# A change to a kernel

A Trainium2 kernel in raw Bass. Each change is traced through the code before it is run; then its result is given, and at the end why.

## The inputs

From the reference program:

~~~python
D_MODEL = 1024
BATCH = 1
SEQ = 256
DEPTH = 1
LRU_HEADS = 8
LRU_WIDTH = D_MODEL // 2
LRU_HEAD_DIM = LRU_WIDTH // LRU_HEADS
LRU_CONV = 4
LRU_C = 8.0
ATTN_HEADS = 8
ATTN_WIDTH = D_MODEL // 2
HEAD_DIM = ATTN_WIDTH // ATTN_HEADS
MIX_WIDTH = LRU_WIDTH + ATTN_WIDTH
IN_WIDTH = 2 * LRU_WIDTH + 3 * ATTN_WIDTH
MOBA_BLOCK = 256
MOBA_TOPK = 3
Q_CHUNK = 32
D_FF = 2816
FFN_CONV = 3
EPS = 1e-6
kernel_name = 'hybrid_rglru_moba_convffn'
_drawn_inputs = setup_inputs
def setup_inputs(seed: int = 0) -> dict:
    key = jax.random.key(seed)
    ks = jax.random.split(key, 24)
    f32 = jnp.float32
    def nrm(k, shape, scale):
        return jax.random.normal(k, shape, f32) * scale
    def gain(k, n):
        return 1.0 + 0.05 * jax.random.normal(k, (DEPTH, n), f32)
    u = jax.random.uniform(ks[11], (DEPTH, LRU_WIDTH), f32, 0.9, 0.999)
    a_base = u ** (1.0 / LRU_C)
    return {
        'x': nrm(ks[0], (BATCH, SEQ, D_MODEL), 1.0),
        'mix_norm_g': gain(ks[1], D_MODEL),
        'w_in': nrm(ks[2], (DEPTH, D_MODEL, IN_WIDTH), D_MODEL ** -0.5),
        'lru_conv_w': nrm(ks[3], (DEPTH, LRU_CONV, LRU_WIDTH), LRU_CONV ** -0.5),
        'lru_conv_b': nrm(ks[4], (DEPTH, LRU_WIDTH), 0.02),
        'lru_w_a': nrm(ks[5], (DEPTH, LRU_HEADS, LRU_HEAD_DIM, LRU_HEAD_DIM), LRU_HEAD_DIM ** -0.5),
        'lru_b_a': nrm(ks[6], (DEPTH, LRU_WIDTH), 0.02),
        'lru_w_i': nrm(ks[7], (DEPTH, LRU_HEADS, LRU_HEAD_DIM, LRU_HEAD_DIM), LRU_HEAD_DIM ** -0.5),
        'lru_b_i': nrm(ks[8], (DEPTH, LRU_WIDTH), 0.02),
        'lru_lambda': jnp.log(a_base) - jnp.log1p(-a_base),
        'q_norm_g': gain(ks[9], HEAD_DIM),
        'k_norm_g': gain(ks[10], HEAD_DIM),
        'lru_out_g': gain(ks[12], LRU_WIDTH),
        'attn_out_g': gain(ks[13], ATTN_WIDTH),
        'w_out': nrm(ks[14], (DEPTH, MIX_WIDTH, D_MODEL), MIX_WIDTH ** -0.5),
        'ffn_norm_g': gain(ks[15], D_MODEL),
        'w_up': nrm(ks[16], (DEPTH, D_MODEL, 2 * D_FF), D_MODEL ** -0.5),
        'ffn_conv_w': nrm(ks[17], (DEPTH, FFN_CONV, 2 * D_FF), FFN_CONV ** -0.5),
        'ffn_conv_b': nrm(ks[18], (DEPTH, 2 * D_FF), 0.02),
        'w_down': nrm(ks[19], (DEPTH, D_FF, D_MODEL), D_FF ** -0.5),
    }
def setup_inputs(seed=0):
    import zlib
    import numpy as np
    out = dict(_drawn_inputs(seed))
    spreads = {}
    factors = {'lru_b_a': 21.553, 'lru_b_i': 8.0, 'ffn_conv_b': 4.836}
    for name, (base, spread) in spreads.items():
        noise = np.random.default_rng([zlib.crc32(name.encode()), seed]).standard_normal(out[name].shape)
        drawn = base * np.exp(spread * noise) if base else spread * noise
        out[name] = jnp.asarray(drawn.astype(out[name].dtype))
    for name, factor in factors.items():
        out[name] = (out[name] * factor).astype(out[name].dtype)
    return out
~~~

## The kernel

This version passes the check below. Parts that the changes do not touch are left out, as marked.

~~~python
from contextlib import ExitStack
import concourse.bass as bass
from concourse import mybir
F32 = mybir.dt.float32
F32R = mybir.dt.float32r
ACT = mybir.ActivationFunctionType
ALU = mybir.AluOpType
AX_X = mybir.AxisListType.X
P = 128
HALF = P // 2
D_MODEL = 1024
SEQ = 256
LRU_WIDTH = 512
LRU_HEADS = 8
LRU_HEAD_DIM = LRU_WIDTH // LRU_HEADS
# ... lines 16 to 19 left out
HEAD_DIM = ATTN_WIDTH // HEADS
# ... lines 21 to 23 left out
KC = D_MODEL // P
TT = SEQ // P
LC = LRU_WIDTH // P
STEPS = D_FF // P
UNIT = 1024
RAW = 6
RING = 6
# ... lines 31 to 34 left out
KEYS = [P, 2 * P]
KEY_AT = [0, P]
SCORES = sum(KEYS)
U_Q, U_K, U_X, U_Y, U_V, U_O = 0, 4, 8, 12, 16, 20
VECTOR_HI = (1, 0, 2, 17, 18, 20, 21, 19, 22)
VECTOR_AHEAD = (20, 21, 22)
U_FFN = 28
LOOP_STEPS = 4
# ... lines 43 to 46 left out
U_LAST = U_FFN + 3 * STEPS - 1
UNITS = U_LAST + 1
DMAS = UNITS // 2
assert LRU_WIDTH == ATTN_WIDTH
assert (STEPS - 2) % LOOP_STEPS == 0 and LOOP_UNITS % RING == 0 and LOOP_UNITS == 2 * RAW and UNITS % 2 == 0
def up_units(s):
    at = U_FFN + max(3 * s - 1, 0)
    return at, at + 1
def down_unit(s):
    return U_LAST if s == STEPS - 1 else U_FFN + 3 * s + 4
CONSUMED = list(range(U_FFN))
# ... lines 58 to 67 left out
MIX_G, CONV_W, CONV_B, B_A, B_I, LAMBDA = 0, 8, 24, 28, 32, 36
LRU_G, ATTN_G, FFN_G, Q_G, K_G = 40, 44, 48, 56, 57
FFN_W, FFN_B = 58, 58 + FFN_CONV * 2 * STEPS
N_PAR = FFN_B + 2 * STEPS
def build_layer(nc, x, stream, params, gates, out):
    with ExitStack() as ctx:
        def sb(name, shape, dt=F32):
            return ctx.enter_context(nc.sbuf_tensor(name, shape, dt))
        def sem(name):
            return ctx.enter_context(nc.semaphore(name))
        bank = [ctx.enter_context(nc.psum_tensor(f"bank{b}", [P, 512], F32)) for b in range(8)]
        raw = [sb(f"raw{r}", [P, 2 * UNIT]) for r in range(RAW)]
        w_hi = [sb(f"w_hi{r}", [P, UNIT], F32R) for r in range(RING)]
        w_lo = [sb(f"w_lo{r}", [P, UNIT], F32R) for r in range(RING)]
# ... lines 82 to 84 left out
        mix_hi = sb("mix_hi", [P, KC, SEQ], F32R)
        mix_lo = sb("mix_lo", [P, KC, SEQ], F32R)
# ... lines 87 to 100 left out
        ident = sb("ident", [P, P])
        ones = sb("ones", [P, P])
        par = sb("par", [P, N_PAR])
        mix_g = sb("mix_g", [P, KC])
        small = sb("small", [P, 208])
# ... lines 106 to 109 left out
        probs = [tile[:, at:at + SCORES] for tile, at in prob_home]
# ... lines 111 to 113 left out
        prod = [gate_i[:, j, :] for j in range(2)]
        cross = [[tanh_a[:, 2 * which + j, :] for j in range(2)] for which in range(2)]
        joined = [[ygate[:, 2 * which + j, :] for j in range(2)] for which in range(2)]
        w_gate = p_T[:, 4:8, :].rearrange("p h s -> p (h s)")[:, 0:2 * LC * P].rearrange(
            "p (g c j) -> p g c j", g=2, c=LC)
        x_norm = [flat(decay), flat(gate_i)]
        h_plain = xc
        sq_tok = flat(p_T)[:, 2560:3072]
        y_sq, a_sq = flat(xc), flat(q_T)
        y_pairs, y_sq_sum = flat(gate_r)[:, 0:512], gate_r[:, 2, :]
        a_pairs, a_sq_sum = flat(k_T)[:, 0:512], k_T[:, 2, :]
        eps = small[:, 0:1]
        x_ss, x_rms, x_rstd = small[:, 2:4], small[:, 4:6], small[:, 6:8]
        lam_u, lam_z, lam_z2, lam_s, log_c = (small[:, 8 + 4 * j:12 + 4 * j] for j in range(5))
        row_sum = small[:, 28:44].rearrange("p (h m) -> p h m", m=TT)
        neg_max = small[:, 44:60].rearrange("p (h m) -> p h m", m=TT)
        row_rec = small[:, 60:76].rearrange("p (h m) -> p h m", m=TT)
        q_scale = small[:, 76:80]
        out_rms, out_rstd = small[:, 80:84], small[:, 84:88]
        y_rstd, a_rstd = out_rstd[:, 0:TT], out_rstd[:, TT:2 * TT]
        f_ss, f_sum, f_rms, f_rstd = small[:, 200:205], small[:, 94:96], small[:, 96:98], small[:, 98:100]
        lam_p = small[:, 100:104]
        x_part, x_mean = small[:, 206:207], small[:, 207:208]
        warm_out = small[:, 1:2]
        qk_ss, qk_rms, qk_rstd = (small[:, 104 + 32 * j:136 + 32 * j].rearrange("p (g h) -> p g h", h=HEADS)
                                  for j in range(3))
        raw_landed = [sem(f"raw_landed{r}") for r in range(RAW)]
        x_landed = [sem(f"x_landed{m}") for m in range(TT)]
        par_landed, gain_landed = sem("par_landed"), sem("gain_landed")
        gates_landed = sem("gates_landed")
        out_stored = sem("out_stored")
        hi_done, lo_done, unit_used = sem("hi_done"), sem("lo_done"), sem("unit_used")
        ones_done, consts = sem("ones_done"), sem("consts")
        dist_done = sem("dist_done")
        warm, x_normed = sem("warm"), [sem(f"x_normed{m}") for m in range(TT)]
        plain_done = sem("plain_done")
        x_sq, x_mean_done = sem("x_sq"), sem("x_mean_done")
        own_hi, q_scale_done, f_added = sem("own_hi"), sem("q_scale_done"), sem("f_added")
        x_rms_done, x_rec = sem("x_rms_done"), sem("x_rec")
        xT, hT_hi, hT_lo = [sem(f"xT{m}") for m in range(TT)], sem("hT_hi"), sem("hT_lo")
        conv_base, conv_done = sem("conv_base"), sem("conv_done")
        gates_done, gates_read = sem("gates_done"), sem("gates_read")
        lam_exp, log_c_done = sem("lam_exp"), sem("log_c_done")
        decay_done, a2_done, one_m_a2, root_done = sem("decay_done"), sem("a2_done"), sem("one_m_a2"), sem("root_done")
        lru_in, scan_done = sem("lru_in"), sem("scan_done")
        ygate_done, y_done, y_sq_done, y_chunks = sem("ygate_done"), sem("y_done"), sem("y_sq_done"), sem("y_chunks")
        y_hi, wy_done = sem("y_hi"), sem("wy_done")
        mix_ready = sem("mix_ready")
        out_rec, y_added = sem("out_rec"), sem("y_added")
        qk_sq, qk_sum, qk_rms_done, qk_norm = sem("qk_sq"), sem("qk_sum"), sem("qk_rms_done"), sem("qk_norm")
        qkT, qkT_read = sem("qkT"), sem("qkT_read")
        v_half, v_ready = sem("v_half"), sem("v_ready")
        scores, shifted, probs_done = sem("scores"), sem("shifted"), sem("probs_done")
        row_rec_done, probs_scaled = sem("row_rec_done"), sem("probs_scaled")
        vector_scaled = sem("vector_scaled")
        pT, pT_read = sem("pT"), sem("pT_read")
        o_done, a_sq_done, a_chunks, out_sum, out_rms_done, a_hi = (
            sem("o_done"), sem("a_sq_done"), sem("a_chunks"), sem("out_sum"), sem("out_rms_done"), sem("a_hi"))
        wout_done, x2_done, f_sq, f_rms_done, f_rec, f_normed = (
            sem("wout_done"), sem("x2_done"), sem("f_sq"), sem("f_rms_done"), sem("f_rec"), sem("f_normed"))
        fT, fT_hi, fT_lo = sem("fT"), sem("fT_hi"), sem("fT_lo")
        up_base, conv_g_done, conv_v_done, gelu_done, act_ready = (
            sem("up_base"), sem("conv_g_done"), sem("conv_v_done"), sem("gelu_done"), sem("act_ready"))
        tap_g, tap_v, prod_done, act_hi_done = sem("tap_g"), sem("tap_v"), sem("prod_done"), sem("act_hi_done")
        cross_out, joined_g, joined_v = sem("cross_out"), sem("joined_g"), sem("joined_v")
        chain = sem("chain")
        pool_chain = sem("pool_chain")
        down_done, final = sem("down_done"), sem("final")
        last_added = sem("last_added")
        def raw_unit(u):
            return raw[(u // 2) % RAW][:, UNIT * (u % 2):UNIT * (u % 2 + 1)]
        def by_chunk(tile):
            return tile[:, :].rearrange("p (kc n) -> p kc n", kc=KC)
        def up_bank(s, which):
            return bank[(0, 1, 6, 7)[2 * (s % 2) + which]]
        Q_ACC, K_ACC, X_ACC = bank[0:2], bank[2:4], bank[4:8]
        Y_ACC, V_ACC = bank[2:4], bank[4:6]
        QK_T = bank[0:4]
        S_BANK, P_BANK = (*bank[0:4], *bank[0:2], *bank[4:6]), (*bank[6:8], *bank[0:2])
# ... lines 193 to 198 stand in the diff
        DOWN = (bank[4], bank[5], bank[2], bank[3])
        END_PIECES = ((0, slice(0, 512), DOWN[0][:, 0:512]), (0, slice(512, 1024), DOWN[1][:, 0:512]),
                      (1, slice(0, 512), DOWN[2][:, 0:512]), (1, slice(512, 768), DOWN[3][:, 0:256]),
                      (1, slice(768, 1024), bank[1][:, 0:256]))
        def hi_count(u):
            return u + 1 - sum(v <= u for v in VECTOR_HI)
        def lo_count(u):
            return LO_UNITS.index(u) + 1 if u in LO_UNITS else u + 1
        def x_at(m, kc):
            tile, at = (bank[2 + kc % 4], kc // 4) if m == 0 else (bank[6 + kc // 4], kc % 4)
            return tile[:, P * at:P * (at + 1)]
        GATE_ORDER = (0, 2, 1, 3)
        def gate_acc(g, c):
            at = SEQ * (1 - c // 2)
            return X_ACC[2 * (c % 2) + g][:, at:at + SEQ]
        def f_at(m, kc):
            return bank[((2, 3, 6, 4), (2, 3, 4, 5))[m][kc % 4]][:, P * (kc // 4):P * (kc // 4 + 1)]
        def a_at(c):
            return A_ACC[c // 2][:, SEQ * (c % 2):SEQ * (c % 2 + 1)]
# ... lines 218 to 221 left out
        block = ctx.enter_context(nc.Block())
        @block.sync
        def _(sp):
# ... lines 225 to 247 left out
            for i, (m, cols, _) in enumerate(END_PIECES):
                sp.wait_ge(final, i + 1)
                sp.dma_start(out_t[m][:, cols], x_tok[:, m, cols]).then_inc(out_stored, 16)
            sp.wait_ge(out_stored, 16 * len(END_PIECES))
        @block.gpsimd
        def _(pool):
            pool.dma_start(mix_g[:, :], params[:, MIX_G:MIX_G + KC]).then_inc(gain_landed, 16)
            pool.memset(eps, EPS).then_inc(consts, 1)
            pool.wait_ge(ones_done, 1)
            pool.affine_select(out=ident[:, :], in_=ones[:, :], compare_op=ALU.is_equal, fill=0.0, base=0,
# ... lines 258 to 273 left out
            for h in range(POOL_HEADS):
                pool.wait_ge(row_rec_done, h // 2 + 1)
                for m in range(TT):
                    part = probs[h][:, KEY_AT[m]:KEY_AT[m] + KEYS[m]]
                    pool.tensor_scalar(part, part, row_rec[:, h, m:m + 1], None, ALU.mult).then_inc(probs_scaled, 1)
        @block.scalar
        def _(act):
            def hi(u, it=None):
                act.wait_ge(raw_landed[(u // 2) % RAW], at_pass(it, 16, 16 * (u // 2 // RAW + 1)))
                if u >= RING:
                    act.wait_ge(unit_used, at_pass(it, LOOP_UNITS, USED[u - RING]))
                act.activation(w_hi[u % RING][:, :], raw_unit(u), ACT.Copy).then_inc(hi_done, 1)
            def his(*units):
                for u in units:
                    hi(u)
            act.wait_ge(consts, 1)
            act.activation(warm_out, eps, ACT.Sqrt).then_inc(warm, 1)
            def x_square(m, cols):
                act.wait_ge(x_landed[m], 16)
                act.activation(flat(ygate)[:, cols], x_tok[:, m, cols], ACT.Square,
                               accum_out=x_ss[:, m:m + 1]).then_inc(x_sq, 1)
            def x_root(m, bias):
                act.wait_ge(x_sq, m + 1)
                act.activation(x_rms[:, m:m + 1], x_ss[:, m:m + 1], ACT.Sqrt, bias=bias,
                               scale=1.0 / D_MODEL).then_inc(x_rms_done, 1)
            def x_scale(m):
                act.wait_ge(x_rec, m + 1)
                act.activation(x_norm[m][:, 0:F_CUT], x_tok[:, m, 0:F_CUT], ACT.Copy,
                               scale=x_rstd[:, m:m + 1]).then_inc(x_normed[m], 1)
            def x_ready(m, kc):
                act.wait_ge(xT[m], kc % 4 + 1 if m == 0 else kc // 4 + 1)
            def plain(kc):
                x_ready(0, kc)
                act.activation(h_plain[:, kc, 0:P], x_at(0, kc), ACT.Copy,
                               scale=mix_g[:, kc:kc + 1]).then_inc(plain_done, 1)
            def h_part(m, kc):
                x_ready(m, kc)
                if m == 0 and kc >= 6:
                    act.wait_ge(hT_lo, LO_ORDER.index((0, kc - 4)) + 1)
                act.activation(h_hi[:, kc, P * m:P * (m + 1)], x_at(m, kc), ACT.Copy,
                               scale=mix_g[:, kc:kc + 1]).then_inc(hT_hi, 1)
            def plain_hi(kc):
                act.wait_ge(plain_done, 2)
                act.activation(h_hi[:, kc, 0:P], h_plain[:, kc, 0:P], ACT.Copy).then_inc(hT_hi, 1)
            x_square(0, slice(512, 1024))
# ... lines 319 to 326 left out
            x_square(1, slice(0, 1024))
            x_root(1, eps)
            x_scale(1)
            for at in HI_ORDER[2:14]:
                h_part(*at)
            plain_hi(0)
            plain_hi(1)
            his(3)
            his(4, 5, 6, 7, 8)
            act.wait_ge(par_landed, 16)
            def squares(g, acc, last_unit):
# ... lines 338 to 340 left out
                act.activation(sq_tok, acc[:, :], ACT.Square).then_inc(qk_sq, 1)
            def roots(g):
                act.wait_ge(qk_sum, g + TT)
                act.activation(qk_rms[:, g:g + TT, :], qk_ss[:, g:g + TT, :], ACT.Sqrt, bias=eps,
                               scale=1.0 / HEAD_DIM).then_inc(qk_rms_done, 1)
            def conv_first(c):
                act.wait_ge(unit_used, U_X + c + 1)
                w3 = CONV_W + (LRU_CONV - 1) * LC + c
                act.activation(xc[:, c, :], X_ACC[c][:, 0:SEQ], ACT.Identity, bias=par[:, CONV_B + c:CONV_B + c + 1],
                               scale=par[:, w3:w3 + 1]).then_inc(conv_base, 1)
            def exps(h):
                act.wait_ge(shifted, h + 1)
                for m in range(TT):
                    part = slice(KEY_AT[m], KEY_AT[m] + KEYS[m])
                    act.activation(probs[h][:, part], probs[h][:, part], ACT.Exp, scale=-1.0,
                                   bias=neg_max[:, h, m:m + 1],
                                   accum_out=row_sum[:, h, m:m + 1]).then_inc(probs_done, 1)
            def p_out(h):
                act.wait_ge(pT, h + 1)
                act.activation(p_T[:, h, :], P_BANK[h % 4][:, 0:SCORES], ACT.Copy).then_inc(pT_read, 1)
            squares(0, Q_ACC[0], U_K - 1)
            squares(1, Q_ACC[1], U_K - 1)
            roots(0)
            his(9, 10, 11)
            squares(2, K_ACC[0], U_X - 1)
            squares(3, K_ACC[1], U_X - 1)
            roots(2)
            his(12, 13)
# ... lines 369 to 371 left out
            for c in range(LC):
                act.wait_ge(qkT, c + 1)
                act.activation(q_T[:, c, :], QK_T[c][:, 0:SEQ], ACT.Copy, scale=q_scale[:, c:c + 1])
                act.activation(k_T[:, c, :], QK_T[c][:, SEQ:2 * SEQ], ACT.Copy,
                               scale=par[:, K_G:K_G + 1]).then_inc(qkT_read, 1)
            his(14)
# ... lines 378 to 380 left out
            act.activation(lam_u, lam_z, ACT.Exp, scale=-1.0).then_inc(lam_exp, 1)
# ... lines 382 to 386 left out
            his(15, 16)
            for n, c in enumerate(GATE_ORDER):
                act.wait_ge(gates_done, 2 * (n // 2) + 2)
                act.activation(gate_r[:, c, :], gate_acc(0, c), ACT.Sigmoid, bias=par[:, B_A + c:B_A + c + 1])
                for rows, swapped in ((slice(0, HALF), slice(HALF, P)), (slice(HALF, P), slice(0, HALF))):
                    ins = act.activation(gate_i[rows, c, :], gate_acc(1, c)[swapped, :], ACT.Sigmoid,
                                         bias=par[rows, B_I + c:B_I + c + 1])
# ... lines 394 to 396 left out
            for c in range(LC):
                act.activation(decay[:, c, :], gate_r[:, c, :], ACT.Exp, scale=log_c[:, c:c + 1])
                act.activation(tanh_a[:, c, :], gate_r[:, c, :], ACT.Tanh,
                               scale=log_c[:, c:c + 1]).then_inc(decay_done, 1)
# ... lines 401 to 406 left out
            act.activation(flat(tanh_a), flat(tanh_a), ACT.Sqrt, scale=-1.0).then_inc(root_done, 1)
# ... lines 408 to 413 left out
            def y_to_hi(c):
                act.activation(mix_hi[:, c, :], ygate[:, c, :], ACT.Copy,
                               scale=par[:, LRU_G + c:LRU_G + c + 1]).then_inc(y_hi, 1)
            def v_out(m):
                if m == 0:
                    act.wait_ge(v_half, 1)
                else:
                    act.wait_ge(unit_used, U_O)
                act.activation(v_tok[:, m, :], V_ACC[m][:, :], ACT.Copy).then_inc(v_ready, 1)
            v_out(0)
            v_out(1)
            act.wait_ge(y_done, 1)
            y_to_hi(0)
            y_to_hi(1)
            act.activation(y_sq, flat(ygate), ACT.Square).then_inc(y_sq_done, 1)
            y_to_hi(2)
            y_to_hi(3)
            his(23)
            for j in range(2):
                act.wait_ge(o_done, j + 1)
                act.activation(a_sq[:, 512 * j:512 * (j + 1)], A_ACC[j][:, :], ACT.Square).then_inc(a_sq_done, 1)
# ... lines 435 to 444 stand in the diff
                if i:
                    act.wait_ge(f_sq, i)
                act.activation(sq_tok[:, 0:cols.stop - cols.start], x_tok[:, m, cols], ACT.Square,
                               accum_out=f_ss[:, i:i + 1]).then_inc(f_sq, 1)
            def f_norm(m):
                last = (1, len(A_PIECES) - 1)[m]
                act.wait_ge(f_added, (1, 3)[m])
                act.wait_ge(f_sq, last + 1)
                act.activation(f_rms[:, m:m + 1], f_ss[:, last:last + 1], ACT.Sqrt, bias=f_sum[:, m:m + 1],
                               scale=1.0 / D_MODEL).then_inc(f_rms_done, 1)
                act.wait_ge(f_rec, m + 1)
                act.activation(x_norm[m][:, 0:F_CUT], x_tok[:, m, 0:F_CUT], ACT.Copy,
                               scale=f_rstd[:, m:m + 1]).then_inc(f_normed, 1)
            def f_part(m, kc):
                tok = slice(P * m, P * (m + 1))
# ... lines 460 to 462 left out
                act.activation(h_hi[:, kc, tok], f_at(m, kc), ACT.Copy,
                               scale=par[:, FFN_G + kc:FFN_G + kc + 1]).then_inc(fT_hi, 1)
            his(U_FFN, U_FFN + 1)
# ... lines 466 to 476 left out
            def ffn_cross(s, which, it=None):
                act.wait_ge(unit_used, at_pass(it, LOOP_UNITS, USED[up_units(s)[which]]))
                act.activation(cross[which][s % 2], up_bank(s, which)[:, SEQ:2 * SEQ], ACT.Copy).then_inc(cross_out, 1)
            def ffn_base(s, which, it=None):
# ... lines 481 to 484 left out
                act.activation((conv_g, conv_v)[which][s % 2], joined[which][s % 2], ACT.Identity,
                               bias=par[:, bass.ds(col + FFN_B, 1)],
                               scale=par[:, bass.ds(col + (FFN_W + 4 * STEPS), 1)]).then_inc(up_base, 1)
# ... lines 488 to 490 left out
            def ffn_act_hi(s, it=None):
# ... lines 492 to 494 left out
                act.activation(act_hi[:, s % 2, :], prod[s % 2], ACT.Copy).then_inc(act_hi_done, 1)
# ... lines 496 to 507 left out
            his(*up_units(1))
            ffn_cross(0, 0)
            act.activation(warm_out, eps, ACT.Gelu_apprx_tanh).then_inc(warm, 1)
# ... lines 511 to 513 left out
            his(down_unit(0))
# ... lines 515 to 529 left out
        @block.vector
        def _(dve):
# ... lines 532 to 536 left out
            def hi(u):
                dve.wait_ge(raw_landed[(u // 2) % RAW], 16 * (u // 2 // RAW + 1))
                if u >= RING:
                    dve.wait_ge(unit_used, u - RING + 1)
                dve.tensor_copy(w_hi[u % RING][:, :], raw_unit(u)).then_inc(own_hi, 1)
            def lo(u, it=None):
                if u in VECTOR_HI:
                    if u >= RING and u not in VECTOR_AHEAD:
                        hi(u)
                    dve.wait_ge(own_hi, VECTOR_HI.index(u) + 1)
                else:
                    dve.wait_ge(hi_done, at_pass(it, LOOP_UNITS, hi_count(u)))
                dve.tensor_tensor(w_lo[u % RING][:, :], raw_unit(u), w_hi[u % RING][:, :].bitcast(F32),
                                  ALU.subtract).then_inc(lo_done, 1)
            def los(*units):
                for u in units:
                    lo(u)
# ... lines 554 to 566 left out
            def h_part(m, kc):
                done = HI_ORDER.index((m, kc)) + 1
                dve.wait_ge(hT_hi, done if m == 0 else HI_ORDER.index((1, 4 * (kc // 4) + 3)) + 1)
                tok = slice(P * m, P * (m + 1))
# ... lines 571 to 576 left out
            dve.memset(ones[:, :], 1.0).then_inc(ones_done, 1)
# ... lines 578 to 581 left out
            los(1)
# ... lines 583 to 588 left out
            los(0)
            for at in LO_ORDER[2:6]:
                h_part(*at)
            los(2)
            for at in LO_ORDER[6:10]:
                h_part(*at)
            los(3)
            for at in LO_ORDER[10:14]:
                h_part(*at)
# ... lines 598 to 602 left out
            los(4, 5, 6, 7, 8)
            def head_sums(g):
                dve.wait_ge(qk_sq, g + 1)
                dve.tensor_reduce(qk_ss[:, g, :], sq_tok.rearrange("p (h d) -> p h d", h=HEADS), AX_X,
                                  ALU.add).then_inc(qk_sum, 1)
            def head_norms(g, acc):
                dve.wait_ge(qk_rms_done, g // TT + 1)
                link(dve.reciprocal(qk_rstd[:, g:g + TT, :], qk_rms[:, g:g + TT, :]))
                for m in range(TT):
                    dve.tensor_tensor(qk_tok[:, g + m, :].rearrange("p (h d) -> p h d", h=HEADS),
                                      acc[m][:, :].rearrange("p (h d) -> p h d", h=HEADS),
# ... lines 614 to 624 left out
            def shift(h):
# ... lines 626 to 628 left out
                for m in range(TT):
                    part = slice(KEY_AT[m], KEY_AT[m] + KEYS[m])
                    ins = dve.tensor_tensor_reduce(probs[h][:, part], S_BANK[h][:, part],
                                                   neg_dist[:, part], -slope(h), 3.4e38, ALU.add, ALU.min,
# ... lines 633 to 637 left out
            def row_scale(h):
                dve.wait_ge(probs_done, TT * (h + 1))
                link(dve.reciprocal(row_rec[:, h, :], row_sum[:, h, :]))
                for m in range(TT):
                    part = probs[h][:, KEY_AT[m]:KEY_AT[m] + KEYS[m]]
                    dve.tensor_scalar(part, part, row_rec[:, h, m:m + 1], None, ALU.mult).then_inc(vector_scaled, 1)
# ... lines 644 to 646 left out
            los(9, 10, 11)
# ... lines 648 to 650 left out
            los(12, 13)
            conv_rest(0)
            conv_rest(1)
            los(14)
# ... lines 655 to 662 left out
            los(15, 16)
# ... lines 664 to 682 left out
            los(17, 18)
# ... lines 684 to 692 left out
            los(19)
# ... lines 694 to 703 left out
            los(20)
            def y_to_lo(c):
                dve.wait_ge(y_hi, c + 1)
                dve.scalar_tensor_tensor(mix_lo[:, c, :], ygate[:, c, :], par[:, LRU_G + c:LRU_G + c + 1],
                                         mix_hi[:, c, :].bitcast(F32), ALU.mult, ALU.subtract).then_inc(mix_ready, 1)
            def chunk_sums(pairs, sums, sq, done):
                link(dve.tensor_tensor(pairs, sq[:, 0:512], sq[:, 512:1024], ALU.add))
                dve.tensor_tensor(sums, pairs[:, 0:SEQ], pairs[:, SEQ:2 * SEQ], ALU.add).then_inc(done, 1)
            y_to_lo(0)
            los(21)
            y_to_lo(1)
            dve.wait_ge(y_sq_done, 1)
            chunk_sums(y_pairs, y_sq_sum, y_sq, y_chunks)
            los(22)
            y_to_lo(2)
            y_to_lo(3)
            los(23)
            dve.wait_ge(a_sq_done, 2)
            chunk_sums(a_pairs, a_sq_sum, a_sq, a_chunks)
            for c in range(LC):
# ... lines 724 to 744 stand in the diff
                if i == len(A_PIECES) - 1:
                    dve.wait_ge(unit_used, U_FFN)
                else:
                    dve.wait_ge(wout_done, i + 1)
                dve.scalar_tensor_tensor(x_tok[:, m, cols], acc, a_rstd[:, m:m + 1], x_tok[:, m, cols],
                                         ALU.mult, ALU.add).then_inc(x2_done, 1)
            def f_mean(i):
                m = A_PIECES[i][0]
                dve.wait_ge(f_sq, i + 1)
                if i in (0, 2):
                    dve.tensor_scalar(f_sum[:, m:m + 1], f_ss[:, i:i + 1], 1.0 / D_MODEL, EPS, ALU.mult,
                                      ALU.add).then_inc(f_added, 1)
                else:
                    dve.wait_ge(f_added, 2)
                    dve.scalar_tensor_tensor(f_sum[:, m:m + 1], f_ss[:, i:i + 1], 1.0 / D_MODEL, f_sum[:, m:m + 1],
# ... lines 760 to 766 left out
            def f_part(m, kc):
                tok = slice(P * m, P * (m + 1))
# ... lines 769 to 774 left out
            los(U_FFN + 1)
# ... lines 776 to 792 left out
            def ffn_taps(s, which, tapped, done, it=None):
                dve.wait_ge(up_base, at_pass(it, 2 * LOOP_STEPS, 2 * s + which + 1))
                acc, col = (conv_g, conv_v)[which][s % 2], at_pass(it, LOOP_STEPS, s + which * STEPS)
                dve.scalar_tensor_tensor(acc[:, 1:SEQ], joined[which][s % 2][:, 0:SEQ - 1],
                                         par[:, bass.ds(col + (FFN_W + 2 * STEPS), 1)], acc[:, 1:SEQ],
                                         ALU.mult, ALU.add).then_inc(tapped, 1)
                dve.wait_ge(tapped, at_pass(it, LOOP_STEPS, s + 1))
                dve.scalar_tensor_tensor(acc[:, 2:SEQ], joined[which][s % 2][:, 0:SEQ - 2],
                                         par[:, bass.ds(col + FFN_W, 1)], acc[:, 2:SEQ],
# ... lines 802 to 822 left out
            los(*up_units(1))
# ... lines 824 to 843 left out
            last = x_tok[:, TT - 1, 768:1024]
            dve.tensor_tensor(last, last, DOWN[3][:, 256:512], ALU.add).then_inc(last_added, 1)
            for i, (m, cols, acc) in enumerate(END_PIECES):
# ... lines 847 to 849 left out
                dve.tensor_tensor(x_tok[:, m, cols], x_tok[:, m, cols], acc, ALU.add).then_inc(final, 1)
        @block.tensor
        def _(pe):
            def three(acc, lhs_hi, lhs_lo, rhs_hi, rhs_lo, first, last, lo_ready=None, resumed=False):
                pe.matmul(acc, lhs_hi, rhs_hi, start=first, stop=False, skip_group_check=resumed)
                pe.matmul(acc, lhs_hi, rhs_lo, start=False, stop=False, skip_group_check=resumed)
                if lo_ready is not None:
                    pe.wait_ge(*lo_ready)
                return pe.matmul(acc, lhs_lo, rhs_hi, start=False, stop=last, skip_group_check=resumed)
            def split(u, it=None):
                pe.wait_ge(lo_done, at_pass(it, LOOP_UNITS, lo_count(u)))
            def cols_unit(u, acc, it=None, h_ready=None):
                split(u, it)
                whi, wlo = by_chunk(w_hi[u % RING]), by_chunk(w_lo[u % RING])
                for kc in range(KC):
                    if h_ready is not None:
                        pe.wait_ge(h_ready, KC + kc + 1)
                    ins = three(acc, whi[:, kc, :], wlo[:, kc, :], h_hi[:, kc, :], h_lo[:, kc, :],
                                kc == 0, kc == KC - 1)
                ins.then_inc(unit_used, 1)
            def rows_product(u, kc, m, banks):
                cols, tok = slice(512 * (kc % 2), 512 * (kc % 2 + 1)), slice(P * m, P * (m + 1))
                return three(banks[m][:, :], h_hi[:, kc, tok], h_lo[:, kc, tok],
                             w_hi[u % RING][:, cols], w_lo[u % RING][:, cols], kc == 0, kc == KC - 1)
            def first_product(m, kc):
                u, cols, tok = kc // 2, slice(512 * (kc % 2), 512 * (kc % 2 + 1)), slice(P * m, P * (m + 1))
                pe.wait_ge(own_hi, VECTOR_HI.index(u) + 1)
                pe.wait_ge(hT_hi, HI_ORDER.index((m, kc)) + 1)
                pe.matmul(Q_ACC[m][:, :], h_hi[:, kc, tok], w_hi[u][:, cols], start=False, stop=False)
                split(u)
                pe.matmul(Q_ACC[m][:, :], h_hi[:, kc, tok], w_lo[u][:, cols], start=False, stop=False)
                pe.wait_ge(hT_lo, LO_ORDER.index((m, kc)) + 1)
                return pe.matmul(Q_ACC[m][:, :], h_lo[:, kc, tok], w_hi[u][:, cols], start=False, stop=False)
            def rows_unit(u, first_unit, banks):
                split(u)
# ... lines 885 to 893 left out
            def q_part(m, kc, h_part, w_part, first=False, last=False):
                cols, tok, at = slice(512 * (kc % 2), 512 * (kc % 2 + 1)), slice(P * m, P * (m + 1)), kc // 2
                return pe.matmul(Q_ACC[m][:, :], h_part[:, kc, tok], w_part[at][:, cols], start=first, stop=last)
            def q_by_kind(parts):
                for m, kc in parts:
                    u = U_Q + kc // 2
                    if u in VECTOR_HI:
                        pe.wait_ge(own_hi, VECTOR_HI.index(u) + 1)
                    else:
                        pe.wait_ge(hi_done, hi_count(u))
                    pe.wait_ge(hT_hi, HI_ORDER.index((m, kc)) + 1)
                    q_part(m, kc, h_hi, w_hi, first=(m, kc) == (1, 0))
                for m, kc in sorted(parts, key=lambda at: lo_count(U_Q + at[1] // 2)):
                    split(U_Q + kc // 2)
                    q_part(m, kc, h_hi, w_lo)
                for m, kc in sorted(parts, key=LO_ORDER.index):
                    pe.wait_ge(hT_lo, LO_ORDER.index((m, kc)) + 1)
                    ins = q_part(m, kc, h_lo, w_hi, last=kc == KC - 1)
                return ins
            def down_like(u, banks, m, n, lhs_hi, lhs_lo, first, last, lo_ready):
                tok = slice(P * m, P * (m + 1))
                return three(banks[2 * m + n][:, :], lhs_hi[:, tok], lhs_lo[:, tok],
                             w_hi[u % RING][:, 512 * n:512 * (n + 1)], w_lo[u % RING][:, 512 * n:512 * (n + 1)],
                             first, last, lo_ready, 2 * m + n == 3)
            def warm_up(products, tile):
                for _ in range(products):
                    pe.matmul(tile[:, 0:P], ones[:, :], ones[:, :], start=True, stop=True)
            pe.wait_ge(ones_done, 1)
            warm_up(WARM_UP, bank[0])
            pe.wait_ge(consts, 2)
            def transpose_x(m):
                pe.wait_ge(x_normed[m], 2)
                for group in (((0, 4), (1, 5), (2, 6), (3, 7)), (range(0, 4), range(4, 8)))[m]:
                    for kc in group:
                        ins = pe.transpose(x_at(m, kc), x_norm[m][:, P * kc:P * (kc + 1)], ident[:, :])
# ... lines 929 to 939 left out
            def transpose_qk(c):
                for g in range(2 * TT):
                    ins = pe.transpose(QK_T[c][:, P * g:P * (g + 1)], qk_tok[:, g, P * c:P * (c + 1)], ident[:, :])
                ins.then_inc(qkT, 1)
            def score_part(h, m):
                c, rows_h = h // 2, slice(HEAD_DIM * (h % 2), HEAD_DIM * (h % 2 + 1))
# ... lines 946 to 960 left out
            def transpose_p(h):
# ... lines 962 to 971 left out
                for b in range(SCORES // P):
                    ins = pe.transpose(P_BANK[h % 4][:, P * b:P * (b + 1)], probs[h][:, P * b:P * (b + 1)],
                                       ident[:, :])
                ins.then_inc(pT, 1)
            def gates_product(c):
                pe.wait_ge(conv_done, LC)
                even, odd = slice(0, HALF), slice(HALF, P)
                for g, rows, cols in ((0, even, even), (1, odd, even), (1, even, odd), (0, odd, odd)):
                    ins = pe.matmul(gate_acc(g, c)[cols, :], w_gate[rows, g, c, rows], xc[rows, c, :], start=True,
# ... lines 981 to 985 left out
            for kc in range(2):
                for m in range(TT):
                    cols, tok = slice(512 * kc, 512 * (kc + 1)), slice(P * m, P * (m + 1))
                    pe.matmul(K_ACC[m][:, :], h_hi[:, kc, tok], w_hi[U_K][:, cols], start=kc == 0, stop=False)
            split(U_K)
            for kc in range(2):
                for m in range(TT):
                    cols, tok = slice(512 * kc, 512 * (kc + 1)), slice(P * m, P * (m + 1))
                    pe.matmul(K_ACC[m][:, :], h_hi[:, kc, tok], w_lo[U_K][:, cols], start=False, stop=False)
                    ins = pe.matmul(K_ACC[m][:, :], h_lo[:, kc, tok], w_hi[U_K][:, cols], start=False, stop=False)
# ... lines 996 to 1019 left out
            pe.wait_ge(shifted, HEADS)
            rows_unit(U_V, U_V, V_ACC)
            rows_unit(U_V + 1, U_V, V_ACC)
            for h in range(4, HEADS):
                transpose_p(h)
            rows_unit(U_V + 2, U_V, V_ACC)
            split(U_V + 3)
            for m in range(TT):
                for k in range(2):
                    kc, cols, tok = KC - 2 + k, slice(512 * k, 512 * (k + 1)), slice(P * m, P * (m + 1))
                    at = (U_V + 3) % RING
                    ins = three(V_ACC[m][:, :], h_hi[:, kc, tok], h_lo[:, kc, tok],
                                w_hi[at][:, cols], w_lo[at][:, cols], False, k == 1)
                ins.then_inc((v_half, unit_used)[m], 1)
            def out_sums():
                pe.wait_ge(y_chunks, 1)
                pe.wait_ge(a_chunks, 1)
                for n, squares in enumerate((y_sq_sum, a_sq_sum)):
                    for m in range(TT):
                        ins = pe.matmul(OUT_SUM[:, TT * n + m:TT * n + m + 1], squares[:, P * m:P * (m + 1)],
                                        ones[:, 0:1], start=True, stop=True)
                ins.then_inc(out_sum, 1)
            def out_piece(u, piece, first, last):
                kc, (m, cols, acc) = u - U_O, piece
                tok = slice(P * m, P * (m + 1))
# ... lines 1045 to 1052 stand in the diff
                half, v_head = slice(HEAD_DIM * (h % 2), HEAD_DIM * (h % 2 + 1)), slice(HEAD_DIM * h, HEAD_DIM * (h + 1))
                queries, at = slice(P * m, SEQ), KEY_AT[m] if m == 0 else 2 * P
                return pe.matmul(a_at(h // 2)[half, queries], v_tok[:, m, v_head], p_T[:, h, at:at + SEQ - P * m],
                                 start=m == 0 and h // 2 % 2 == 0, stop=m == TT - 1, skip_group_check=True)
            pe.wait_ge(pT_read, HEADS)
            pe.wait_ge(v_ready, 1)
            for h in range(HEADS):
                attend(h, 0)
            pe.wait_ge(v_ready, TT)
            for h in range(HEADS):
                ins = attend(h, 1)
# ... lines 1064 to 1079 stand in the diff
                pe.wait_ge(f_normed, 2 * m + 2)
                for group in ((0, 4), (1, 5), (2, 6), (3, 7)):
                    if group == (3, 7):
                        pe.wait_ge(x2_done, 3 if m == 0 else 4)
                    for k in group:
                        ins = pe.transpose(f_at(m, k), x_norm[m][:, P * k:P * (k + 1)], ident[:, :])
                    ins.then_inc(fT, 1)
            for j in range(LC, KC):
                split(U_O + j)
                for i in range(2):
                    ins = a_piece(U_O + j, i)
                    if j == KC - 1:
                        ins.then_inc(wout_done, 1)
            for i in range(2, len(A_PIECES)):
                for j in range(LC, KC):
                    if i == 4 and j == LC:
                        transpose_f(0)
                    ins = a_piece(U_O + j, i)
                    if i == len(A_PIECES) - 1:
                        ins.then_inc(unit_used, 1)
                if i < len(A_PIECES) - 1:
                    ins.then_inc(wout_done, 1)
            def first_parts(which):
                u = up_units(0)[which]
                return u, by_chunk(w_hi[u % RING]), by_chunk(w_lo[u % RING]), up_bank(0, which)
            def first_high(which, m, kc):
                _, whi, _, acc = first_parts(which)
                tok = slice(P * m, P * (m + 1))
                out = acc[:, :].rearrange("p (b t) -> p b t", b=2)[:, :, tok]
                pe.wait_ge(fT_lo, KC * m + kc + 1)
                pe.matmul(out, whi[:, kc, :], h_both[:, kc, :, tok], start=m == 0 and kc == 0, stop=False,
                          skip_group_check=True)
            def first_low(which, tok, chunks, last=False):
                u, _, wlo, acc = first_parts(which)
                split(u)
                for kc in chunks:
                    ins = pe.matmul(acc[:, tok], wlo[:, kc, :], h_hi[:, kc, tok], start=False,
                                    stop=last and kc == KC - 1, skip_group_check=True)
                return ins
            pe.wait_ge(hi_done, hi_count(U_FFN + 1))
# ... lines 1120 to 1123 left out
            first_low(0, slice(0, P), range(KC))
            transpose_f(1)
            first_low(1, slice(0, P), range(KC))
# ... lines 1127 to 1129 left out
            first_low(0, slice(P, SEQ), range(KC), True).then_inc(unit_used, 1)
            first_low(1, slice(P, SEQ), range(KC), True).then_inc(unit_used, 1)
            def ffn_up(s, it=None):
                for which, u in enumerate(up_units(s)):
                    if s >= 2:
                        pe.wait_ge((joined_g, joined_v)[which], at_pass(it, LOOP_STEPS, s - 1))
                    whi, wlo, acc = by_chunk(w_hi[u % RING]), by_chunk(w_lo[u % RING]), up_bank(s, which)
                    pe.wait_ge(hi_done, at_pass(it, LOOP_UNITS, hi_count(u)))
                    for kc in range(KC):
                        pe.matmul(acc[:, :], whi[:, kc, :], h_both[:, kc, :, :].rearrange("p b t -> p (b t)"),
                                  start=kc == 0, stop=False)
                    split(u, it)
                    for kc in range(KC):
                        ins = pe.matmul(acc[:, 0:SEQ], wlo[:, kc, :], h_hi[:, kc, :], start=False, stop=kc == KC - 1)
                    ins.then_inc(unit_used, 1)
            def ffn_down(s, it=None):
                u = down_unit(s)
                split(u, it)
# ... lines 1148 to 1153 left out
            def ffn_end():
                def product(i, s, first=False):
                    m, cols, acc = END_PIECES[i]
                    tok, u = slice(P * m, P * (m + 1)), down_unit(s)
                    return three(acc, act_hi[:, s % 2, tok], act_lo[:, s % 2, tok], w_hi[u % RING][:, cols],
                                 w_lo[u % RING][:, cols], first, s == STEPS - 1,
                                 (act_ready, STEPS) if s == STEPS - 1 else None, i == 3)
                split(down_unit(STEPS - 2))
# ... lines 1162 to 1164 left out
                split(U_LAST)
# ... lines 1166 to 1183 left out
def lay_out(v, np):
    def by_channels(w, col, width, n):
        part = w[:, col:col + width].reshape(KC, P, n, P)
        return part.transpose(2, 1, 0, 3).reshape(n, P, UNIT)
    def by_rows(w, n):
        per = UNIT // w.shape[1]
# ... lines 1190 to 1198 left out
    units = np.concatenate([
        by_rows(w_in[:, 1024:1536], 4),
        by_rows(w_in[:, 1536:2048], 4),
        by_channels(w_in, 0, LRU_WIDTH, LC),
        by_channels(w_in, LRU_WIDTH, LRU_WIDTH, LC),
# ... lines 1204 to 1207 left out
    rows = [v["mix_norm_g"], v["lru_conv_w"], v["lru_conv_b"], v["lru_b_a"], v["lru_b_i"], v["lru_lambda"],
            v["lru_out_g"], v["attn_out_g"], v["ffn_norm_g"], v["q_norm_g"], v["q_norm_g"], v["k_norm_g"],
            v["k_norm_g"], v["ffn_conv_w"], v["ffn_conv_b"]]
    params = np.concatenate([r.reshape(-1) for r in rows]).reshape(N_PAR, P).T
    gates = np.zeros((2, LC, P, P), v["lru_w_a"].dtype)
    for g, w in enumerate((v["lru_w_a"][0], v["lru_w_i"][0])):
        for h in range(LRU_HEADS):
            at = LRU_HEAD_DIM * (h % 2)
            gates[g, h // 2, at:at + LRU_HEAD_DIM, at:at + LRU_HEAD_DIM] = w[h]
# ... lines 1217 to 1233 left out
~~~

## The check

Each version is built for the chip and then run in the instruction-level simulator with its race detector on. The run must end, and the outputs must be finite and agree with the reference within bounds. A version can fail by a data race, a semaphore race, a deadlock, NaN or inf, wrong values, a read of memory that it has not written, or a refusal by the build. The simulator fills memory that was never written with NaN and refuses most reads of bytes that still belong to an earlier tile.

## Change 1, to the kernel above

~~~diff
--- before.py
+++ after.py
@@ -193,6 +193,7 @@
         OUT_SUM, A_ACC = bank[5][:, 0:2 * TT], (bank[4], bank[2])
         Y_PIECES = ((0, slice(0, 512), bank[0][:, 0:512]), (0, slice(512, 1024), bank[1][:, 0:512]),
                     (1, slice(0, 512), bank[6][:, 0:512]), (1, slice(512, 1024), bank[7][:, 0:512]))
+        Y_ENDS = (2, 0, 3, 1)
         A_PIECES = ((0, slice(0, 512), bank[2][:, 0:512]), (0, slice(512, 1024), bank[3][:, 0:512]),
                     (1, slice(0, 512), bank[4][:, 0:512]), (1, slice(512, 768), bank[5][:, 0:256]),
                     (1, slice(768, 1024), bank[7][:, 0:256]))
@@ -435,10 +436,9 @@
             for c in range(LC):
                 act.activation(mix_hi[:, LC + c, :], a_at(c), ACT.Copy,
                                scale=par[:, ATTN_G + c:ATTN_G + c + 1]).then_inc(a_hi, 1)
-            his(24, 25, 26)
+            his(24, 25, 26, 27)
             act.wait_ge(out_sum, 1)
             act.activation(out_rms, OUT_SUM, ACT.Sqrt, bias=eps, scale=1.0 / LRU_WIDTH).then_inc(out_rms_done, 1)
-            his(27)
             def f_square(i):
                 m, cols, _ = A_PIECES[i]
                 act.wait_ge(x2_done, i + 1)
@@ -724,21 +724,21 @@
                 dve.wait_ge(a_hi, 2 if c < 2 else LC)
                 dve.scalar_tensor_tensor(mix_lo[:, LC + c, :], a_at(c), par[:, ATTN_G + c:ATTN_G + c + 1],
                                          mix_hi[:, LC + c, :].bitcast(F32), ALU.mult, ALU.subtract).then_inc(mix_ready, 1)
-            los(24, 25, 26)
+            los(24, 25, 26, 27)
             dve.wait_ge(out_rms_done, 1)
             dve.reciprocal(out_rstd, out_rms).then_inc(out_rec, 1)
             dve.wait_ge(out_rec, 1)
             def y_add(i):
                 m, cols, acc = Y_PIECES[i]
-                if i == len(Y_PIECES) - 1:
+                if i == Y_ENDS[-1]:
                     dve.wait_ge(unit_used, U_O + LC)
                 else:
-                    dve.wait_ge(wy_done, i + 1)
+                    dve.wait_ge(wy_done, Y_ENDS.index(i) + 1)
                 dve.scalar_tensor_tensor(x_tok[:, m, cols], acc, y_rstd[:, m:m + 1], x_tok[:, m, cols],
                                          ALU.mult, ALU.add).then_inc(y_added, 1)
-            for i in range(len(Y_PIECES)):
+            for i in Y_ENDS:
                 y_add(i)
-            los(27, U_FFN)
+            los(U_FFN)
             dve.wait_ge(y_added, len(Y_PIECES))
             def f_add(i):
                 m, cols, acc = A_PIECES[i]
@@ -1045,8 +1045,6 @@
                 pe.wait_ge(mix_ready, kc + 1)
                 return three(acc, mix_hi[:, kc, tok], mix_lo[:, kc, tok], w_hi[u % RING][:, cols],
                              w_lo[u % RING][:, cols], kc == first, kc == last)
-            def y_piece(u, i):
-                return out_piece(u, Y_PIECES[i], 0, LC - 1)
             def a_piece(u, i):
                 return out_piece(u, A_PIECES[i], LC, KC - 1)
             def attend(h, m):
@@ -1064,16 +1062,28 @@
                 if h % 4 == 3:
                     ins.then_inc(o_done, 1)
             pe.wait_ge(shifted, HEADS)
+            def y_half(j, part, i, rows):
+                u, (m, cols, acc) = U_O + j, Y_PIECES[i]
+                lhs, rhs = ((mix_hi, w_hi), (mix_hi, w_lo), (mix_lo, w_hi))[part]
+                first = j == 0 and part == 0 and (i < 2) == (rows.start == 0)
+                last = j == LC - 1 and part == 2 and (i < 2) == (rows.start != 0)
+                return pe.matmul(acc, lhs[rows, j, P * m:P * (m + 1)], rhs[u % RING][rows, cols], start=first,
+                                 stop=last, skip_group_check=True)
+            upper, lower = slice(0, HALF), slice(HALF, P)
             for j in range(LC):
-                if j == LC - 1:
-                    out_sums()
-                u = U_O + j
-                split(u)
-                for i in range(len(Y_PIECES)):
-                    ins = y_piece(u, i)
-                    if j == LC - 1 and i < len(Y_PIECES) - 1:
-                        ins.then_inc(wy_done, 1)
+                split(U_O + j)
+                pe.wait_ge(mix_ready, j + 1)
+                for part in range(3):
+                    for i in range(len(Y_PIECES)):
+                        ends = j == LC - 1 and part == 2 and i >= 2
+                        ins = y_half(j, part, i, upper)
+                        if ends:
+                            ins.then_inc(wy_done, 1)
+                        ins = y_half(j, part, (i + 2) % 4, lower)
+                        if ends and i == 2:
+                            ins.then_inc(wy_done, 1)
                 ins.then_inc(unit_used, 1)
+            out_sums()
             pe.wait_ge(mix_ready, KC)
             pe.wait_ge(out_rms_done, 1)
             def transpose_f(m):
~~~

### Trace

1. The hunks, in order.
   - `Y_ENDS = (2, 0, 3, 1)`: a new tuple giving the order in which Y pieces finish.
   - Scalar: `hi(27)` moves ahead of the `out_sum` wait. It touches `w_hi[3]` and `hi_done`.
   - Vector: `lo(27)` moves ahead of the `out_rms_done` wait. It touches `w_lo[3]` and `lo_done`. `y_add` runs in `Y_ENDS` order, with `wy_done` thresholds from that order. `los(U_FFN)` stays after the adds.
   - Tensor: `y_piece` is removed.
   - Tensor: the Y loop becomes 64-row halves over banks 0, 1, 6, 7. `wy_done` and `unit_used` move, and `out_sums()` (bank 5) moves behind the loop.

2. Can `hi(27)` block the scalar queue before `out_sum`? It waits on `USED[21]`. That table is left out, but unit 21 is the Y loop's j = 1, consumed before `out_sums`. By the printed count its end is `unit_used` = 22. Trip j = 1 needs `split(21)` and `mix_ready` >= 2; both come from `los(21)` and `y_to_lo(1)`, which precede `los(24, 25, 26, 27)` on Vector and depend on scalar work (`y_to_hi`) already issued. The raw data is pair 13, slot 13 % 6 = 1, threshold 16 * 3 = 48, the same DMA that unit 26 already waits for. No cycle arises.

3. Is `w_lo[3]` free when `lo(27)` writes it? Slot 27 % 6 = 3 belonged to unit 21. `lo(27)` waits on `hi_done` >= `hi_count(27)`, whose increment comes from the activation that waited for unit 21's consumption. Scalar order is still 24, 25, 26, 27, 28 and Vector's lo order is the same, so `hi_count` and `lo_count` keep their meaning.

4. Trips of the new Y loop. Write U for rows 0 to 63 and L for rows 64 to 127, with the bank after it. Each part issues U0, L6, U1, L7, U6, L0, U7, L1. Products are hi·hi, hi·lo, lo·hi, each with both halves for all four pieces: 24 matmuls per j, 96 in all. Pieces 0..3 each receive U and L for every part, so the contraction over 128 rows is complete.

5. Does `start` clear each bank exactly once, first? At j = 0, part 0, `first` is `(i < 2) == (rows.start == 0)`. U0 (i 0, True == True) starts, L6 (i 2, False == False) starts, U1 starts, L7 starts. U6 (False == True), L0 (True == False), U7 and L1 do not. In each bank the starting matmul is issued before the other half. Its output is [128, 512], the whole bank on all four quadrants, so the clear covers everything the later half accumulates onto. At j = 1 or part 1 no start occurs. At j = 3, part 2, `last` is true for L0, L1, U6, U7, the final write in each bank.

6. Can different row tiles hit one bank at the same time? The Trainium skill's PSUM page says row tiles may not access the same bank at once, with errors or wrong sums if they do. Slots by row tile are U: 0, 1, 6, 7 and L: 6, 7, 0, 1, so the concurrent pairs are (0,6), (1,7), (6,0), (7,1). Among the close cases are L6 against U6 and L0 against the next part's U0. U6 is issued after L7, and matmuls start in program order by the TensorE page. L7 occupies the same rows as L6, so it streams after L6. U6 also follows U1 on its own rows. A full 512-column stream therefore lies between L6's columns and U6's.

7. At the part seam: L1 is position 7 and the next U1 is position 10. Before U1 stand U0 on its own rows and L6, which follows L1 on the lower rows. U7 at position 6 and next L7 at position 11 have U0, L6, U1 between them. The seam from j to j + 1 repeats the same sequence, and the waits there only delay later matmuls. Adjacent instructions never share a bank. At the ends, `attend` used banks 4 and 2 before the loop, and `out_sums` writes bank 5 after it.

8. Are the operands legal? Stationary is [64, 128], moving is [64, 512], output [128, 512] fp32 in one bank. Both operands start at partition 0 or 64 together, which are allowed row positions. `score_part` and `gates_product` already slice 64 rows. Both operands remain F32R `mix_*` and `w_*` tiles. `skip_group_check=True` is given.

9. Signals at j = 3, part 2. For i = 2: U6 increments `wy_done` to 1 and L0 to 2. For i = 3: U7 increments it to 3, and L1 carries `unit_used` to 24. `Y_ENDS.index` gives piece 2 → 1, piece 0 → 2, piece 3 → 3; piece 1 waits `U_O + LC` = 24. Each matches the final write in its bank. One increment on the last matmul stands for earlier ones, since matmuls complete in program order even across tiles.

10. Which waits went with the removed block? `out_piece` waited for `mix_ready` >= kc + 1; the loop now has `pe.wait_ge(mix_ready, j + 1)` once per j before any read. `split(U_O + j)` remains. `mix_lo[:, j]` follows its `mix_hi` chunk through `y_hi`, so `mix_ready` covers both.

11. Does moving `out_sums` stall anything? Trip j = 3 needs `lo(23)` and `mix_ready` 4, both ahead of Vector's `out_rms_done` wait. Then `y_chunks` and `a_chunks` come from Vector work before that wait too. Bank 5 was read by `v_out(1)`, and `pe.wait_ge(v_ready, TT)` precedes. Scalar's read of `OUT_SUM` is guarded against A piece 3 by `out_rms_done`.

12. Vector's reads of banks 0, 1, 6, 7 come after `out_rms_done`, hence after the whole Y loop, besides their own waits. Bank 6 is next written by `transpose_f(0)` behind `f_normed`, and A piece 4 on bank 7 follows that transpose. Vector waits `y_added` >= 4 before `f_add`, so the new piece order is invisible to `x_tok` readers.

13. Weighing: every count, start flag and reuse closes. The riskiest new access is the accumulation of two row tiles into one bank. It is kept apart by `(i + 2) % 4`, which puts the halves two slots away, though a detector stricter about row tiles could object. The forecast is a pass.

Verdict before the run: it passes the check (chance of passing: 84 in 100).

### Result

The version failed with a data race.

~~~text
PsumBankConflict: PSUM bank conflict (core 0): PE WRITE(bank6) and the earlier PE WRITE(bank6) both use PSUM bank 6, partitions 0-31, and nothing orders them: the earlier instruction is PE instruction #449 and engine PE is only synchronized with PE instructions through #431. PSUM collision: two Tensor Engine matmuls from different row tiles (stationary operands at SBUF partitions 64 and 0, tiling mode 64x128) write the same PSUM bank quadrant (partitions 0-127 and 0-127) without ordering. The PE array runs different row tiles of one tiling mode concurrently; on trn2 this is NRT error 1004 (PSUM_COLLISION) at 4 or more fp32 columns per matmul and silently wrong sums at 1-2 columns.
Prior Instruction I-2224 :  PE Matmult out=[dt.float32@bank6_set:[[512, 128], [1, 512]]] in=[dt.float32r@w_hi2_set+65536:[[1024, 64], [1, 512]], dt.float32r@mix_hi_set+131200:[[2048, 64], [1, 128]]] start_tensor_calc=True stop_tensor_calc=False tile_size=(64, 128) tile_position=(64, 0) 
Current Instruction I-2227 :  PE Matmult out=[dt.float32@bank6_set:[[512, 128], [1, 512]]] in=[dt.float32r@w_hi2_set:[[1024, 64], [1, 512]], dt.float32r@mix_hi_set+128:[[2048, 64], [1, 128]]] start_tensor_calc=False stop_tensor_calc=False tile_size=(64, 128) tile_position=(0, 0) 
~~~

## Trying a fix

Step 6 looked straight at this pair, L6 against U6, and wrongly cleared it. PE instruction #449 is L6 (partitions 64 to 127, `start_tensor_calc=True`); I-2227, three issues after I-2224, is U6 from partition 0. Issue distance is no ordering: PE was synchronized only through #431. Here each swap of a bank and quadrant from one row tile to another of the same tiling mode needs a completion wait or an explicit drain.

~~~diff
--- before.py
+++ after.py
@@ -158,5 +158,5 @@
         lru_in, scan_done = sem("lru_in"), sem("scan_done")
         ygate_done, y_done, y_sq_done, y_chunks = sem("ygate_done"), sem("y_done"), sem("y_sq_done"), sem("y_chunks")
-        y_hi, wy_done = sem("y_hi"), sem("wy_done")
+        y_hi, wy_done, y_turn = sem("y_hi"), sem("wy_done"), sem("y_turn")
         mix_ready = sem("mix_ready")
         out_rec, y_added = sem("out_rec"), sem("y_added")
@@ -1066,5 +1066,5 @@
                 u, (m, cols, acc) = U_O + j, Y_PIECES[i]
                 lhs, rhs = ((mix_hi, w_hi), (mix_hi, w_lo), (mix_lo, w_hi))[part]
-                first = j == 0 and part == 0 and (i < 2) == (rows.start == 0)
+                first = j == 0 and part == 0 and (i < 2) == (rows.start != 0)
                 last = j == LC - 1 and part == 2 and (i < 2) == (rows.start != 0)
                 return pe.matmul(acc, lhs[rows, j, P * m:P * (m + 1)], rhs[u % RING][rows, cols], start=first,
@@ -1074,13 +1074,19 @@
                 split(U_O + j)
                 pe.wait_ge(mix_ready, j + 1)
-                for part in range(3):
-                    for i in range(len(Y_PIECES)):
-                        ends = j == LC - 1 and part == 2 and i >= 2
-                        ins = y_half(j, part, i, upper)
-                        if ends:
-                            ins.then_inc(wy_done, 1)
-                        ins = y_half(j, part, (i + 2) % 4, lower)
-                        if ends and i == 2:
-                            ins.then_inc(wy_done, 1)
+                for turn in range(2):
+                    ahead = 2 * ((j + turn + 1) % 2)
+                    if turn == 1:
+                        pe.wait_ge(y_turn, j + 1)
+                    for part in range(3):
+                        for i in (ahead, ahead + 1):
+                            ends = j == LC - 1 and turn == 1 and part == 2
+                            ins = y_half(j, part, i, upper)
+                            if ends:
+                                ins.then_inc(wy_done, 1)
+                            ins = y_half(j, part, (i + 2) % 4, lower)
+                            if ends and i == ahead:
+                                ins.then_inc(wy_done, 1)
+                    if turn == 0:
+                        ins.then_inc(y_turn, 1)
                 ins.then_inc(unit_used, 1)
             out_sums()
~~~

Within a turn each bank belongs to one row tile; the swap waits for the turn's last matmul, whose completion covers the earlier ones. Turns run 2, 0 / 0, 2 / 2, 0 / 0, 2, so trips join without a swap. U6, L0, U7 and L1 now start the banks and also finish them in `Y_ENDS` order, so `wy_done` still fits. The risks are a detector that wants an increment from each row tile, and a later fault so far hidden. Chance of passing: 86 in 100.

The patched version passed the check.

The run confirms that one `y_turn` wait per trip, four in all, orders the row tiles for the detector; the patched version was not run on a chip. This cures the fault: in a turn each bank has one row tile. Given up is overlap across each swap, where no matmul of the next turn starts before the last one completes. The moves of `hi(27)`, `lo(27)` and `out_sums()` were not tested alone.

## Why change 1 failed

By the Trainium skill's PSUM page, different row tiles may not write one bank and quadrant at once, and software must synchronise them. Before the change `three` took all 128 rows of both operands, so each Y bank was written from one row position.

The hazard is real on trn2 where the writes overlap. Two matmuls stand between these two, so whether they would overlap on a chip is unclear (not run).

The trace in hindsight. Step 6 named the right pair, then took start order plus an estimate of streaming time as synchronisation, although the page it cites leaves synchronisation between row tiles to software. Step 7 repeats the argument, and its "Adjacent instructions never share a bank" is spacing, not an order. Its list between U7 and the next L7 also omits L1. Step 13 named the risk but trusted `(i + 2) % 4`.

The printed `gates_product` showed a safe form. Its tuples `(0, even, even)`, `(1, odd, even)`, `(1, even, odd)`, `(0, odd, odd)` give each bank's lower and upper partitions to different row halves, so within one call no quadrant receives two row tiles. Step 8 cited that function only for its 64-row slices. In the failing version `y_half` writes all 128 partitions from both halves, with no wait between them inside a trip. The patched version keeps that output and puts a completion wait at each swap.

Of the trace's other counts, those of steps 4, 5 and 9 hold for change 1: 96 matmuls, one start per bank, and the `wy_done` thresholds.

To carry over. When a change splits a matmul's contraction into row tiles, check that no PSUM bank and quadrant is written from two row positions in the same tiling mode unless a wait for the earlier write's completion or an explicit drain stands between them. Queue order or a few matmuls in between does not settle it.
